# A change to a kernel

A Trainium2 kernel in raw Bass. Each change is traced through the code before it is run; then its result is given, and at the end why.

## The inputs

From the reference program:

~~~python
D_MODEL = 1024
BATCH = 1
SEQ = 1024
DEPTH = 1
CTX_LEN = 256
GRID_W = 64
D_MIX = D_MODEL
MLSTM_HEADS = 4
MLSTM_HEAD_DIM = D_MODEL // 8
D_MLSTM = MLSTM_HEADS * MLSTM_HEAD_DIM
FOURIER_GROUPS = 8
FOURIER_GROUP_DIM = (D_MIX - D_MLSTM) // FOURIER_GROUPS
D_FOURIER = FOURIER_GROUPS * FOURIER_GROUP_DIM
N_DIRS = 2
N_GATE_COLS = N_DIRS * 2 * MLSTM_HEADS
D_IN_PROJ = 4 * D_MLSTM + N_GATE_COLS + D_FOURIER
SPLITS = (2 * D_MLSTM, 3 * D_MLSTM, 4 * D_MLSTM, 4 * D_MLSTM + N_GATE_COLS)
CHUNK = 128
CONV_K = 3
N_EXPERTS = 64
TOP_K = 8
D_EXPERT = D_MODEL // 4
ROUTED_SCALE = 2.5
EXPERT_BLOCK = 128
DEEPNORM_ALPHA = (2.0 * DEPTH) ** 0.25
DEEPNORM_BETA = (8.0 * DEPTH) ** -0.25
LN_EPS = 1e-5
kernel_name = "hybrid_mlstm_fourier_moe_diffusion_block"
_drawn_inputs = setup_inputs
def setup_inputs(seed: int = 0) -> dict:
    key = jax.random.key(seed)
    ks = jax.random.split(key, 24)
    def nrm(k, shape, scale):
        return scale * jax.random.normal(k, shape, jnp.float32)
    f_bias = jnp.linspace(3.0, 6.0, MLSTM_HEADS, dtype=jnp.float32)
    gate_b = jnp.stack([nrm(ks[9], (DEPTH, N_DIRS, MLSTM_HEADS), 0.1),
                        f_bias + nrm(ks[10], (DEPTH, N_DIRS, MLSTM_HEADS), 0.1)], axis=2)
    return {
        "x": nrm(ks[0], (BATCH, SEQ, D_MODEL), 1.0),
        "c": nrm(ks[1], (BATCH, D_MODEL), 1.0),
        "ctx": nrm(ks[2], (BATCH, CTX_LEN, D_MODEL), 1.0),
        "c_ctx": nrm(ks[3], (D_MODEL,), 1.0),
        "w_ada": nrm(ks[4], (DEPTH, D_MODEL, 6 * D_MODEL), 0.5 * D_MODEL ** -0.5),
        "b_ada": nrm(ks[5], (DEPTH, 6 * D_MODEL), 0.02),
        "w_in": nrm(ks[6], (DEPTH, D_MODEL, D_IN_PROJ), D_MODEL ** -0.5),
        "conv_w": nrm(ks[7], (DEPTH, CONV_K, CONV_K, 2 * D_MLSTM), 1.0 / CONV_K),
        "conv_b": nrm(ks[8], (DEPTH, 2 * D_MLSTM), 0.02),
        "gate_b": gate_b,
        "head_g": 1.0 + nrm(ks[11], (DEPTH, D_MLSTM), 0.02),
        "w_out": nrm(ks[12], (DEPTH, D_MIX, D_MODEL), DEEPNORM_BETA * D_MIX ** -0.5),
        "ln1_g": 1.0 + nrm(ks[13], (DEPTH, D_MODEL), 0.02),
        "ln1_b": nrm(ks[14], (DEPTH, D_MODEL), 0.02),
        "w_router": nrm(ks[15], (DEPTH, D_MODEL, N_EXPERTS), D_MODEL ** -0.5),
        "router_bias": nrm(ks[16], (DEPTH, N_EXPERTS), 0.01),
        "w_expert_gu": nrm(ks[17], (DEPTH, N_EXPERTS, D_MODEL, 2 * D_EXPERT), D_MODEL ** -0.5),
        "w_expert_down": nrm(ks[18], (DEPTH, N_EXPERTS, D_EXPERT, D_MODEL), DEEPNORM_BETA * D_EXPERT ** -0.5),
        "w_shared_gu": nrm(ks[19], (DEPTH, D_MODEL, 2 * D_EXPERT), D_MODEL ** -0.5),
        "w_shared_down": nrm(ks[20], (DEPTH, D_EXPERT, D_MODEL), DEEPNORM_BETA * D_EXPERT ** -0.5),
        "ln2_g": 1.0 + nrm(ks[21], (DEPTH, D_MODEL), 0.02),
        "ln2_b": nrm(ks[22], (DEPTH, D_MODEL), 0.02),
    }
def setup_inputs(seed=0):
    import zlib
    import numpy as np
    out = dict(_drawn_inputs(seed))
    spreads = {}
    factors = {'ctx': 7.257,
     'c_ctx': 5.605,
     'conv_b': 8.0,
     'head_g': 33.219,
     'ln2_g': 7.511,
     'ln2_b': 7.771}
    for name, (base, spread) in spreads.items():
        noise = np.random.default_rng([zlib.crc32(name.encode()), seed]).standard_normal(out[name].shape)
        drawn = base * np.exp(spread * noise) if base else spread * noise
        out[name] = __import__('jax').numpy.asarray(drawn.astype(out[name].dtype))
    for name, factor in factors.items():
        out[name] = (out[name] * factor).astype(out[name].dtype)
    return out
~~~

## The kernel

This version passes the check below. Parts that the changes do not touch are left out, as marked.

~~~python
from contextlib import ExitStack
import numpy as np
import concourse.bass as bass
from concourse import mybir
P = 128
D = 1024
KT = D // P
SEQ = 1024
CTX = 256
NTC = CTX // P
NTX = SEQ // P
NT = NTC + NTX
# ... lines 13 to 17 left out
NE = 64
TOPK = 8
DE = 256
XW = D + NE
MAXB = P
NBUF = 2
WE = KT * 2 * DE + (DE // P) * D
# ... lines 25 to 39 left out
I32 = mybir.dt.int32
# ... lines 41 to 49 left out
def constant_tiles():
# ... lines 51 to 68 left out
    for b in range(2):
        s = slice(b * g, (b + 1) * g)
# ... lines 71 to 75 left out
    half = np.where(n == SEQ // 4, 0.5, 1.0)[:, None]
    dft = np.zeros((SEQ // 4 + 1, 2 * NEV + 2 * NOD), np.float32)
    dft[:, 0:NEV] = half * np.cos(ev)
    dft[:, NEV:2 * NEV] = np.sin(ev)
    dft[:, 2 * NEV:2 * NEV + NOD] = np.cos(od)
    dft[0:SEQ // 4, 2 * NEV + NOD:] = (half * np.sin(od))[1:]
    return c, np.ascontiguousarray(dft)
def build(nc, a, out):
    ctx = ExitStack()
    with ctx:
        def sb(name, cols, dt=F32, parts=P):
            return ctx.enter_context(nc.sbuf_tensor(name, [parts, cols], dt))
# ... lines 88 to 92 left out
        cst = sb("cst", C_END)
        A0, B0, C0, D0 = 0, 10240, 19496, 40000
        arena_base = (nc.sbuf_base + 31) // 32 * 32
        arena = sb("arena", ARENA)
# ... lines 97 to 102 left out
        ccol = sb("ccol", 16)
        silc = sb("silc", 16)
        modc = sb("modc", 2 * 16)
        convw = sb("convw", 8 * 9)
        convb = sb("convb", 8)
        gateb = sb("gateb", 2)
        stats = sb("stats", 12)
        mv = sb("mv", 2 * NT)
        veps = sb("veps", NT)
        rstd = sb("rstd", NT)
        mprev = sb("mprev", NT + 1)
        COL = sb("COL", NT * 24)
        dgl = sb("dgl", NT * 8)
        DEC = sb("DEC", NT * 8)
        den = sb("den", 4)
        rec = sb("rec", 4)
        idxg = sb("idxg", 2, U32)
        idxs = sb("idxs", 2, U32)
        ysum, ymean, yvar = (sb(n_, NTX) for n_ in ("ysum", "ymean", "yvar"))
        zrow = sb("zrow", P, parts=RP)
        hst = sb("hst", 24)
        hmv = sb("hmv", 64)[:, :].rearrange("p (b h n) -> p b h n", b=8, h=4)
        hveps = sb("hveps", 32)[:, :].rearrange("p (b h) -> p b h", b=8)
        hrstd = sb("hrstd", 32)[:, :].rearrange("p (b h) -> p b h", b=8)
        hbias = sb("hbias", 32)[:, :].rearrange("p (b h) -> p b h", b=8)
        mvj = sb("mvj", 4)[:, :].rearrange("p (b n) -> p b n", b=2)
        mvk = sb("mvk", 4)[:, :].rearrange("p (b n) -> p b n", b=2)
        def overlay(name, o, cols, dt):
            return nc.alloc_sbuf_tensor_at(name, [P, cols], dt, offset=arena_base + 4 * o)
# ... lines 132 to 168 left out
        def row(i):
            return arena[:, (D0, D0 + NR, D0 + 2 * NR, C0 + 17536, C0 + 17536 + NR)[i]:(D0, D0 + NR, D0 + 2 * NR, C0 + 17536, C0 + 17536 + NR)[i] + NR]
        Ra, Rf, Rl, Rb, Rm = (row(i)[0:RP] for i in range(5))
        Ri, Rw, Re = Ra, Rl, Rb
        colsA, colsB = row(1)[0:GP], row(2)[0:RP]
# ... lines 174 to 195 left out
        KC = KB + 8 * 512
        m8 = at(KC, 64)
        s8 = at(KC + 64, 64)
        ssum = at(KC + 128, 8)
        cnt, nbf, bend, bbase, zr, n2 = (at(KC + 136 + 64 * i, 64) for i in range(6))
        cnti = arena[:, KC + 520:KC + 584].bitcast(I32)
        p8 = at(KC + 584, 64)
        b8 = at(KC + 648, 64)
        s8i = arena[:, KC + 712:KC + 776].bitcast(I32)
        b8i = arena[:, KC + 776:KC + 840].bitcast(I32)
        ebc, xid, lastp = (at(KC + 840 + i, 1) for i in range(3))
        filled, nfill = (at(KC + 844 + 64 * i, 64) for i in range(2))
        trows = [arena[0:1, KC + 1024 + P * i:KC + 1024 + P * i + P] for i in range(4)]
        NOH = 3
        onehot = overlay("onehot", C0, NOH * 2 * TOPK * P, mybir.dt.float16)[:, :].rearrange("p (b v k n) -> p b v k n", b=NOH, v=2, k=TOPK)
        oneP, oneB = onehot[:, :, 0], onehot[:, :, 1]
        counting = overlay("counting", C0 + 16384, 2 * P + 512 + NE, F32R)
        lt_r, ones_r = counting[:, 0:P], counting[:, P:2 * P]
# ... lines 214 to 221 stand in the diff
        hTL = overlay("shared_hT", C0 + 3584, 1024, F32R)[:, :].rearrange("p (v b k n) -> p v b k n", v=2, b=2, k=2)
        hTLh, hTLl = hTL[:, 0], hTL[:, 1]
        wsgu = at(A0 + 2048, 4096)
        wsguh, wsgul = (overlay(f"shared_gu_{v}", o, 4096, F32R) for v, o in (("high", A0 + 6144), ("low", A0 + 2048)))
        wsd = at(B0, 2048)
        wsdh, wsdl = (overlay(f"shared_down_{v}", o, 2048, F32R) for v, o in (("high", A0), ("low", B0)))
        tlow = [overlay(f"t_low{i}", C0 + 8192 + 4096 * i, 4096, F32R)[:, :].rearrange("p (k n) -> p k n", k=4) for i in range(2)]
        thigh = [overlay(f"t_high{i}", o, 1024, F32R)[:, :].rearrange("p (k n) -> p k n", k=8) for i, o in enumerate((C0 + 19008, B0 + 2048))]
        wsplit = overlay("split_weights", A0, 4 * WE, F32R)
        xg = at(4 * WE, 2 * XW).rearrange("p (b n) -> p b n", b=2)
        MX = 4 * WE + 2 * XW
        xh = overlay("split_rows", MX, 4 * 1024 + 4 * P, F32R)
        xTh = [xh[:, 2048 * i:2048 * i + 1024] for i in range(2)]
        xTl = [xh[:, 2048 * i + 1024:2048 * i + 2048] for i in range(2)]
        hTh, hTl = xh[:, 4096:4096 + 2 * P], xh[:, 4096 + 2 * P:4096 + 4 * P]
        sg, hx = (at(MX + 4096 + 4 * P + 512 * i, 512).rearrange("p (b n) -> p b n", b=2) for i in range(2))
        raw = overlay("raw_weights", D0 - WE, 2 * WE, F32)
        assert MX + 4096 + 4 * P + 1024 <= D0 - WE
        yB = at(D0 + 6144, 2048).rearrange("p (b n) -> p b n", b=2)
        gcol = sb("gcol", 2)
        g2B, lg2, lb2 = (at(D0 - WE + i * 1024, 1024) for i in range(3))
        z_full = [at(D0 - WE + 3072, 1024), at(A0 + 4096, 1024)]
        zsplit = overlay("split_results", A0, 4 * 1024, F32R)
        zh = [zsplit[:, 2048 * i:2048 * i + 1024] for i in range(2)]
        zl = [zsplit[:, 2048 * i + 1024:2048 * i + 2048] for i in range(2)]
        alphaI = at(A0 + 5120, P)
        squares = [at(A0 + 6144 + 1024 * i, 1024) for i in range(2)]
        yres = [at(4 * WE + 1024 * i, 1024) for i in range(6)] + [at(MX + 4096 + 4 * P, 1024), at(MX + 4096 + 4 * P + 1024, 1024)]
        assert 4 * WE + 6 * 1024 <= MX + 4096 and MX + 4096 + 4 * P + 2048 <= D0 - WE
        x1_in = [at(D0 - WE + 4096 + 1024 * i, 1024) for i in range(6)] + [at(A0 + 8192 + 1024 * i, 1024) for i in range(2)]
        hot = overlay("token_onehots", D0 - WE + 10240, 2 * SEQ, F32R)[:, :].rearrange("p (b j n) -> p b j n", b=2, j=NTX)
        YBANKS = (psum[:, 2 * 512:4 * 512], psY, psum[:, 0:1024])
        x1_dram = nc.dram_tensor("x1_rows", [SEQ, D], F32, kind="Internal").ap()
        t_dram = nc.dram_tensor("t_rows", [SEQ, XW], F32, kind="Internal").ap()
        y_dram = nc.dram_tensor("sum_rows", [SEQ, D], F32, kind="Internal").ap()
        spare = nc.dram_tensor("spare_rows", [NBUF, D], F32, kind="Internal").ap()
        grow = nc.dram_tensor("modulation_rows", [4, D], F32, kind="Internal").ap()
        job_rows = nc.dram_tensor("job_rows", [2, NT, 2 * HEADS * P], F32, kind="Internal").ap()
        def cols(t, o, n):
# ... lines 261 to 266 stand in the diff
            return (s, NTC - 1 - s) if s < NTC else (s, NTC + NT - 1 - s)
        QKJOBS = [(c, part) for c in range(8) for part in range(3 if c >= 4 else 2)]
        JOBS = [(s, d, tiles_of(s)[d]) for s in range(NT) for d in range(2)]
        NJ = len(JOBS)
        POOL_GAINS = 6
        MASK_READY, WT_READY, SLOTS_READY, EB_READY, IDX_READY = range(1, 6)
        FIRSTX = 2 * NTC
        HTILES = [t - NTC for s, d, t in JOBS[FIRSTX + NTX:]]
        PIECES = [(m, h) for m in (2, 3, 4, 5) for h in range(2)]
        ROWBANKS = ((6, 7), (0, 1), (2, 3), (6, 7))
        SUM_BEHIND = (2, 4, 5, 7)
        XG = [t // 2 for t in range(NT)]
        YG = [0, 1, 2, 2, 3, 3, 3, 3]
        GATEPARTS = [(CTX, CTX + 512, 512), (CTX + 512, CTX, 512), (0, 0, CTX)]
        PROJ = [psN, psY, psX] + [psY if j % 2 else psN for j in range(3, NTX)]
        MIXBANKS = (0, 7)
        GROUPS = [(0, 2), (2, 4), (6, 4)]
        AB_DONE_0, FOURIER_MM_0, QK_DONE_0 = 8, 17, 33
# ... lines 285 to 293 left out
        S = sem
        @block.sync
        def _(sp):
            sp.dma_start(ccol[:, :], a["cc"]).then_inc(S("c_in"), 16)
            for m in range(2):
                sp.dma_start(rows01[m], a["b_ada"][0:1, m * D:(m + 1) * D].to_broadcast([2, D])).then_inc(S("b_in"), 16)
# ... lines 300 to 302 left out
            def load_ada(m, h):
                sp.dma_start(ada[m][:, 4 * h:4 * h + 4, :], drows(a["w_ada"], m * D, (m + 1) * D)[:, 4 * h:4 * h + 4, :]).then_inc(S(f"ada_in{2 * m + h}"), 16)
# ... lines 305 to 313 left out
            def load_piece(i):
# ... lines 315 to 317 left out
                sp.dma_start(piece[i % 2], drows(a["w_ada"], m * D, (m + 1) * D)[:, 4 * h:4 * h + 4, :]).then_inc(S(f"piece_in{i % 2}"), 16)
# ... lines 319 to 321 left out
            for g in range(3):
                sp.dma_start(mrows[g], a["b_ada"][0:1, (g + 2) * D:(g + 3) * D]).then_inc(S("brow_in"), 16)
# ... lines 324 to 327 left out
            sp.dma_start(mrows[3], a["b_ada"][0:1, 5 * D:6 * D]).then_inc(S("brow_in"), 16)
            for i in range(2, 8):
                load_piece(i)
            sp.dma_start(wqk, drows(a["w_qk"], 0, D)).then_inc(S("wqk_in"), 16)
# ... lines 332 to 365 left out
            sp.dma_start(g1B, grow[0:1, :].to_broadcast([P, D])).then_inc(S("rows1_in"), 16)
            sp.dma_start(lg1, a["ln1_g"].to_broadcast([P, D])).then_inc(S("rows1_in"), 16)
            sp.dma_start(lb1, a["ln1_b"].to_broadcast([P, D])).then_inc(S("rows1_in"), 16)
            sp.wait_ge(S("mix_ready"), NTX)
            sp.dma_start(sh2B, grow[1:2, :].to_broadcast([P, D])).then_inc(S("rows1_in"), 16)
            sp.dma_start(sc2B, grow[2:3, :].to_broadcast([P, D])).then_inc(S("rows1_in"), 16)
            def store_tile(j):
                sp.wait_ge(S("ln_ready"), j + 1)
                sp.dma_start(t_dram[P * j:P * j + P, 0:D], lnt[:, j % 2, :]).then_inc(S(f"t_out{j % 2}"), 16)
# ... lines 375 to 387 left out
            def expert_rows(e):
                return slice(e * P, e * P + P) if isinstance(e, int) else bass.ds(e * P, P)
            def expert_of(o):
                return sp.value_load(cols(tbl, o + T_X, 1), min_val=0, max_val=NE - 1)
            def load_gu(e, i):
                sp.dma_start(raw[:, WE * (1 - i):WE * (1 - i) + 4096], a["w_gu"][expert_rows(e), :], max_dma_last_dim=4 * D).then_inc(S(f"gu_in{i}"), 16)
# ... lines 394 to 402 left out
            sp.dma_start(t_dram[0:SEQ, D:XW].rearrange("(t p) n -> p t n", p=P), wt.rearrange("p (t n) -> p t n", t=8)).then_inc(S("pad_out"), 16)
            for j in range(NTX):
                if j == 3:
                    sp.wait_ge(S("gu_in0"), 16)
                    sp.sem_inc(S("gu_ready"), 1)
                    sp.wait_ge(S("dn_in0"), 16)
                    sp.sem_inc(S("dn_ready"), 1)
                if j == 6:
                    sp.wait_ge(S("sgu_done"), NTX)
                    sp.wait_ge(S("table_ready"), 1)
# ... lines 413 to 418 left out
            pairs_of = sp.value_load(pairs_rest[0:1, 1:2], min_val=TOPK // NBUF, max_val=NE // NBUF)
            with sp.Fori(1, pairs_of) as g:
                for i in range(NBUF):
# ... lines 422 to 426 left out
                    sp.sem_inc(S("gu_ready"), 1)
# ... lines 428 to 430 left out
                    sp.sem_inc(S("dn_ready"), 1)
            sp.wait_ge(S("gu_in1"), pairs_of * 16)
            sp.sem_inc(S("gu_ready"), 1)
            sp.wait_ge(S("dn_in1"), pairs_of * 16)
            sp.sem_inc(S("dn_ready"), 1)
            filled_of = sp.value_load(pairs_rest[0:1, 2:3], min_val=TOPK, max_val=NE)
            sp.wait_ge(S("lo_split"), filled_of * 6)
            sp.dma_start(g2B, grow[3:4, :].to_broadcast([P, D])).then_inc(S("tail_in"), 16)
# ... lines 439 to 442 left out
            sp.dma_start(lg2, a["ln2_g"].to_broadcast([P, D])).then_inc(S("rows2_in"), 16)
            sp.dma_start(lb2, a["ln2_b"].to_broadcast([P, D])).then_inc(S("rows2_in"), 16)
            rest_of = sp.value_load(pairs_rest[0:1, 0:1], min_val=NE // 2 - 1, max_val=MAXB // 2 - 1)
# ... lines 446 to 458 left out
        def _(pool):
            def rstd_of(var_ready, v, col, done):
                pool.wait_ge(*var_ready)
                pool.tensor_scalar(veps[:, col:col + 1], v, EPS, None, ALU.add).then_inc(S("pool_step"), 1)
                n["p"] += 1
                pool.wait_ge(S("pool_step"), n["p"])
                pool.tensor_tensor(rstd[:, col:col + 1], veps[:, col:col + 1], cst[:, C_HALF:C_HALF + 1], ALU.pow).then_inc(S(done), 1)
# ... lines 466 to 485 left out
            def head_rstd(g):
                b = slice(2 * g, 2 * g + 2)
# ... lines 488 to 524 left out
            pool.memset(at(4 * WE, 2 * XW), 0.0).then_inc(S("prepared"), 1)
            for i in range(2):
                pool.dma_start(spare[i:i + 1, :], cst[0:1, 0:D]).then_inc(S(f"added{i}"), 16)
# ... lines 528 to 531 left out
            def gather(col, p, nth):
                pool.tensor_copy(idxg[:, p:p + 1], idxT[:, col]).then_inc(S("idx_copied"), 1)
                pool.wait_ge(S("idx_copied"), nth)
                pool.sem_inc(S("passed"), 1)
                pool.indirect_dma_start(out=xg[:, p], out_offset=None, in_=t_dram[:, :],
                                        in_offset=bass.IndirectOffsetOnAxis(ap=idxg[:, p:p + 1], axis=0),
                                        bounds_check=SEQ - 1, oob_is_err=False).then_inc(S(f"gathered{p}"), 16)
            def add_rows(b, p, nth, before):
                pool.wait_ge(S("m_y"), b + 2)
                pool.tensor_copy(idxs[:, p:p + 1], idxT[:, bass.ds(b, 1)]).then_inc(S("idx_copied"), 1)
                pool.wait_ge(S("idx_copied"), nth)
                pool.wait_ge(S(f"added{1 - p}"), before)
                pool.sem_inc(S("passed"), 1)
                pool.indirect_dma_start(out=y_dram[:, :], out_offset=bass.IndirectOffsetOnAxis(ap=idxs[:, p:p + 1], axis=0),
                                        in_=yB[:, p], in_offset=None, bounds_check=SEQ - 1, oob_is_err=False, compute_op=ALU.add).then_inc(S(f"added{p}"), 16)
            pool.wait_ge(S("prepared"), 1)
            gather(slice(0, 1), 0, 1)
            gather(slice(1, 2), 1, 2)
            for c in (2, 3, 4):
                pool.wait_ge(S("m_xb"), c - 1)
                gather(slice(c, c + 1), c % 2, c + 1)
            pool.wait_ge(S("table_ready"), 1)
            rest = pool.value_load(pairs_rest[0:1, 0:1], min_val=NE // 2 - 1, max_val=MAXB // 2 - 1)
            for i in range(2):
                pool.wait_ge(S(f"acc_out{i}"), 64)
            with pool.Fori(0, rest) as i:
                for p in range(2):
                    pool.wait_ge(S("m_xb"), 2 * i + (p + 4))
                    gather(bass.ds(2 * i + (p + 5), 1), 1 - p, 4 * i + (2 * p + 6))
# ... lines 561 to 565 left out
            pool.sem_inc(S("experts_done"), 1)
            for j in range(NTX):
                pool.wait_ge(S("y_mv"), NTX + j + 1)
                pool.tensor_scalar(veps[:, j:j + 1], yvar[:, j:j + 1], 1.0 / D, EPS, ALU.mult, ALU.add).then_inc(S("pool_step"), 1)
# ... lines 570 to 573 left out
        def _(act):
# ... lines 575 to 636 left out
            for r, (o0, o1, w) in enumerate(GATEPARTS):
                act.wait_ge(S("g_done"), r + 1)
                copy(Rf[0:4, o0:o0 + w], bank(r)[64:68, 0:w]).then_inc(S("rl_step"), 1)
                copy(Rf[32:36, o1:o1 + w], bank(r)[96:100, 0:w][:, ::-1]).then_inc(S("rl_step"), 1)
# ... lines 641 to 650 left out
            for t in range(NTC, NT):
# ... lines 652 to 654 left out
                if t == NTC + 3:
                    act.wait_ge(S("front_dve"), W_READY)
                    col_exp(row(1)[64:100], Rw)
                    act.wait_ge(S("front_dve"), E_READY)
                    act.wait_ge(S("rows_exp"), 2)
                    col_exp(row(2)[0:36], Re)
# ... lines 661 to 708 left out
            def w_high(par, chunks):
                for c in chunks:
                    copy(cols(wsplit, (1 - par) * (2 * WE) + 1024 * c, 1024), cols(raw, (1 - par) * WE + 1024 * c, 1024)).then_inc(S("hi_split"), 1)
# ... lines 712 to 741 left out
            act.wait_ge(S("table_ready"), 1)
            act.wait_ge(S("pad_out"), 16)
            act.wait_ge(S("gu_ready"), 1)
            w_high(0, range(2))
            shared_y(NTX - 3)
            shared_hT(NTX - 1)
            w_high(0, range(2, 4))
            shared_y(NTX - 2)
            act.wait_ge(S("dn_ready"), 1)
            w_high(0, range(4, 5))
            shared_y(NTX - 1)
            w_high(0, range(5, 6))
            def x_high(b, p):
                act.wait_ge(S("m_xt"), b + 1)
                if isinstance(b, int) and b == 1:
                    copy(xTh[p], psY).then_inc(S("m_xh"), 1)
                else:
                    copy(xTh[p], psum[:, 0:1024]).then_inc(S("m_xh"), 1)
            def h_high(b):
                act.wait_ge(S("m_ht"), b + 1)
                copy(hTh, bank(7)[:, 0:2 * P]).then_inc(S("m_hh"), 1)
            def y_evac(b, p):
                act.wait_ge(S("block_done"), b + 2)
                act.wait_ge(S(f"added{p}"), 8 * (b - p) + 16)
                copy(yB[:, p], psY).then_inc(S("m_y"), 1)
            def silu(b, p):
                act.wait_ge(S("m_gu"), b + 1)
                act.activation(sg[:, p], bank(3 + p)[:, 0:DE], ACT.Silu).then_inc(S("m_sg"), 1)
            act.sem_inc(S("m_y"), 1)
            x_high(0, 0)
            x_high(1, 1)
# ... lines 773 to 794 stand in the diff
                with act.If_ne(act.to_reg(first), 0):
# ... lines 796 to 810 stand in the diff
                act.wait_ge(S("z_ready"), b + 1)
                copy(zh[b], z_full[b]).then_inc(S("z_high"), 1)
            for j in range(NTX):
                y = YBANKS[j % 3]
                act.wait_ge(S("y_acc"), j + 1)
                act.activation(squares[j % 2], y, ACT.Copy, accum_out=ysum[:, j:j + 1]).then_inc(S("y_step"), 1)
                act.wait_ge(S("y_step"), 2 * j + 1)
                act.activation(ymean[:, j:j + 1], ysum[:, j:j + 1], ACT.Copy, scale=-1.0 / D).then_inc(S("y_step"), 1)
                act.wait_ge(S("y_step"), 2 * j + 2)
                act.activation(squares[j % 2], y, ACT.Square, bias=ymean[:, j:j + 1], accum_out=yvar[:, j:j + 1]).then_inc(S("y_mv"), 1)
        @block.tensor
        def _(pe):
            mm = pe.matmul
            pe.wait_ge(S("sil_ready"), 1)
            for m in range(2):
                for kc in range(8):
                    if kc % 4 == 0:
                        pe.wait_ge(S(f"ada_in{2 * m + kc // 4}"), 16)
# ... lines 829 to 922 left out
            for r, (o0, o1, w) in enumerate(GATEPARTS):
                for k in range(8):
                    ins = mm(bank(r)[0:GP, 0:w], wgate[:, k], uT[:, k, o0:o0 + w], start=(k == 0), stop=(k == 7))
# ... lines 926 to 971 left out
            def update(q, half, b):
                s, d, t = JOBS[q]
                for i in range(2):
                    h = 2 * half + i
# ... lines 976 to 1134 left out
            def x_transposes(b, p, landed):
                pe.wait_ge(S(f"gathered{p}"), landed)
# ... lines 1137 to 1142 left out
                for k in range(8):
                    ins = pe.transpose(bank(5 + k // 4 if isinstance(b, int) and b == 1 else k // 4)[:, P * (k % 4):P * (k % 4) + P], xg[:, p, 0:D][:, k::8], ident)
                ins.then_inc(S("m_xt"), 1)
            def part(par, low, o):
                return cols(wsplit, (1 - par) * (2 * WE) + (WE * low + o), 512)
            def gate_up(b, p, par, e):
                pe.wait_ge(S("m_xb"), b + 1)
                for k in range(8):
                    if k % 2 == 0:
                        pe.wait_ge(S("lo_split"), 6 * e + (k // 2 + 1))
                    xk, xl = (x[:, P * k:P * k + P] for x in (xTh[p], xTl[p]))
                    mm(bank(3 + p), xk, part(par, 0, 512 * k), start=(k == 0), stop=False)
                    mm(bank(3 + p), xk, part(par, 1, 512 * k), start=False, stop=False)
                    ins = mm(bank(3 + p), xl, part(par, 0, 512 * k), start=False, stop=(k == 7))
                ins.then_inc(S("m_gu"), 1)
# ... lines 1158 to 1162 left out
            def down(b, par, e, first=5):
                pe.wait_ge(S("m_hT"), b + 1)
                if first == 5:
                    pe.wait_ge(S("m_y"), b + 1)
                else:
                    pe.wait_ge(S("m_xb"), b + 2)
                pe.wait_ge(S("lo_split"), 6 * e + 6)
                for h in range(2):
                    for k in range(2):
                        hk, hl = (x[:, P * k:P * k + P] for x in (hTh, hTl))
                        o = 4096 + 1024 * k + 512 * h
                        mm(bank(first + h), hk, part(par, 0, o), start=(k == 0), stop=False)
                        mm(bank(first + h), hk, part(par, 1, o), start=False, stop=False)
                        ins = mm(bank(first + h), hl, part(par, 0, o), start=False, stop=(k == 1))
                ins.then_inc(S("block_done"), 1)
            def word(b):
                return word_of(pe, b)
            pe.wait_ge(S("table_ready"), 1)
            pe.sem_inc(S("block_done"), 1)
            x_transposes(0, 0, 16)
# ... lines 1183 to 1200 stand in the diff
            for j in range(NTX):
                y = [YBANKS[j % 3][:, 512 * h:512 * h + 512] for h in range(2)]
                if j >= 3:
                    pe.wait_ge(S("y_used"), j - 2)
                by_pe = j % 2 == 1
                if by_pe:
                    if j < 6:
                        pe.wait_ge(S("rows2_in"), 128)
                    else:
                        pe.wait_ge(S("tail_in"), 48)
                    pe.wait_ge(S("z_split"), 1)
                    for h in range(2):
                        mm(y[h], alphaI, x1_in[j][:, 512 * h:512 * h + 512], start=True, stop=False)
                for b in range(2):
                    pe.wait_ge(S("z_split"), b + 1)
                    for h in range(2):
                        mm(y[h], hot[:, b, j], zh[b][:, 512 * h:512 * h + 512], start=(b == 0 and not by_pe), stop=False)
                        mm(y[h], hot[:, b, j], zl[b][:, 512 * h:512 * h + 512], start=False, stop=False)
# ... lines 1219 to 1223 left out
        def _(dve):
            n = {"c": 0}
            def link(ins):
                n["c"] += 1
                ins.then_inc(S("dve_step"), 1)
                dve.wait_ge(S("dve_step"), n["c"])
            tt, ts, stt = dve.tensor_tensor, dve.tensor_scalar, dve.scalar_tensor_tensor
# ... lines 1231 to 1234 left out
            def norm(t):
                dve.wait_ge(S("rstd_ready"), t + 1)
                ts(xin[t], xin[t], mv[:, 2 * t:2 * t + 1], rstd[:, t:t + 1], ALU.subtract, ALU.mult).then_inc(S("xn_ready"), 1)
            def u_evac(g):
                t0, nt = GROUPS[g]
                w = 0 if g else 1
                for k in range(1, 8, 2):
                    dve.wait_ge(S("tr_done"), 8 * g + k + 1)
                    ts(uT[:, k, P * t0:P * (t0 + nt)], bank((8 * g + k) % 4)[:, 0:P * nt], modc[:, 16 + 2 * k + w:17 + 2 * k + w],
# ... lines 1244 to 1252 left out
            for v in range(2):
                dve.wait_ge(S("ada_mm"), v + 1)
                for h in range(2):
                    r01 = rows01[v][:, 512 * h:512 * h + 512]
                    ins = stt(r01, r01, float(v), bank(4 + 2 * v + h)[0:2, :], ALU.add, ALU.add)
# ... lines 1258 to 1269 left out
            def weigh_rows(i):
                g, half = i // 2, i % 2
                acc = wsum[g % 2]
                dve.wait_ge(S(f"piece_in{i % 2}"), 16 * (i // 2 + 1))
                if half:
# ... lines 1275 to 1277 left out
                for kc in range(4):
                    c = silc[:, 2 * (4 * half + kc):2 * (4 * half + kc) + 1]
                    src = piece[i % 2][:, kc, :]
                    ins = stt(acc, src, c, acc, ALU.mult, ALU.add) if half or kc else ts(acc, src, c, None, ALU.mult)
# ... lines 1282 to 1284 left out
            def modulation_row(g):
                dve.wait_ge(S("brow_in"), 64)
                dve.wait_ge(S("ada_mm"), ROW_MM_0 + g + 1)
                for h in range(2):
                    o = mrows[g][:, 512 * h:512 * h + 512]
                    ins = stt(o, o, 1.0 if g == 2 else 0.0, bank(ROWBANKS[g][h])[0:1, :], ALU.add, ALU.add)
# ... lines 1291 to 1330 left out
            for c in range(8):
# ... lines 1332 to 1335 left out
                for tap in range(9):
                    src = cbuf[c % 2][:, tap // 3:tap // 3 + 16, tap % 3:tap % 3 + 64]
                    w = convw[:, 9 * c + tap:9 * c + tap + 1]
                    ins = ts(cacc, src, w, None, ALU.mult) if tap == 0 else stt(cacc, src, w, cacc, ALU.mult, ALU.add)
                    if tap < 8 or c >= 4:
                        link(ins)
                if c >= 4:
                    if c >= 5:
                        dve.wait_ge(S("siluc_done"), c - 4)
                    for tap in range(3):
                        src = cbufc[:, tap:tap + 256]
                        w = convw[:, 9 * c + 3 + tap:9 * c + 4 + tap]
                        ins = ts(caccc, src, w, None, ALU.mult) if tap == 0 else stt(caccc, src, w, caccc, ALU.mult, ALU.add)
# ... lines 1349 to 1357 left out
            for r, (o0, o1, w) in enumerate(GATEPARTS):
                dve.wait_ge(S("g_done"), r + 1)
                ts(Ra[0:4, o0:o0 + w], bank(r)[0:4, 0:w], gateb[0:4, 0:1], None, ALU.add)
                ins = ts(Ra[32:36, o1:o1 + w], bank(r)[32:36, 0:w][:, ::-1], gateb[32:36, 0:1], None, ALU.add)
            link(ins)
            dve.wait_ge(S("rl_step"), RF_EVAC)
            ts(Rf, Rf, gateb[0:RP, 1:2], None, ALU.add).then_inc(S("front_dve"), 1)
            dve.wait_ge(S("rl_step"), RL_READY)
            link(stt(Rl, Rf, 0.0, Rl, ALU.min, ALU.subtract))
# ... lines 1367 to 1370 left out
            for s in range(NT):
                sl_ = slice(P * s, P * s + P)
# ... lines 1373 to 1381 left out
            stt(Re, Rb, -1.0, Rm, ALU.mult, ALU.subtract).then_inc(S("front_dve"), 1)
# ... lines 1383 to 1385 left out
            ts(Rm, Rm, -1.0, None, ALU.mult).then_inc(S("front_dve"), 1)
# ... lines 1387 to 1403 left out
            def weigh(x):
                dve.wait_ge(S("SD_done"), x + 1)
                dve.wait_ge(S("D_ready"), x + 1)
                stt(Dt[:, x % 2], bank(x % 2), KSCALE, Dt[:, x % 2], ALU.mult, ALU.mult).then_inc(S("P_ready"), 1)
# ... lines 1408 to 1432 left out
            for q, (s, d, t) in enumerate(JOBS):
# ... lines 1434 to 1444 left out
                for half in (1, 0):
                    for i in range(2):
                        h = 2 * half + i
                        dc = DEC[:, 8 * s + 4 * d + h:8 * s + 4 * d + h + 1]
                        ins = stt(Cst[:, d, h], Cst[:, d, h], dc, bank(6 if half else 7)[:, 256 * i:256 * i + VW], ALU.mult, ALU.add)
                    ins.then_inc(S("C_half"), 1)
                if x >= 0:
# ... lines 1452 to 1456 left out
                    link(stt(den4, num[:, :, :, DH], -1.0, e4, ALU.mult, ALU.max))
# ... lines 1458 to 1462 left out
                    else:
                        for h in range(4):
                            hh = H[:, c, P * h:P * h + P]
                            ins = stt(hh, num[:, h // 2, h % 2, 0:DH], rec[:, h:h + 1], hh, ALU.mult, ALU.add)
# ... lines 1467 to 1480 left out
            def residual(j):
# ... lines 1482 to 1486 left out
                stt(y, xres[:, j % 2], ALPHA, y, ALU.mult, ALU.add).then_inc(S("res_used"), 1)
                dve.wait_ge(S("res_used"), j + 1)
                moments(y, mvj[:, j % 2], "y_mv")
            def first_norm(j):
                y = ytmp[:, j % 2]
                dve.wait_ge(S("y_rstd"), j + 1)
                link(stt(y, y, mvj[:, j % 2, 0:1], lg1, ALU.subtract, ALU.mult))
                if j >= 2:
                    dve.wait_ge(S(f"x1_out{j % 2}"), 16 * (j // 2))
                link(stt(x1[:, j % 2], y, rstd[:, j % 2:j % 2 + 1], lb1, ALU.mult, ALU.add))
                moments(x1[:, j % 2], mvk[:, j % 2], "x1_mv", hst[:, 0:12])
            def second_norm(j):
# ... lines 1499 to 1502 left out
                link(stt(lnt[:, j % 2], x1[:, j % 2], mvk[:, j % 2, 0:1], sc2B, ALU.subtract, ALU.mult))
                stt(lnt[:, j % 2], lnt[:, j % 2], rstd[:, 2 + j % 2:3 + j % 2], sh2B, ALU.mult, ALU.add).then_inc(S("ln_ready"), 1)
            def shared_gu_low(c):
                dve.wait_ge(S("ws_hi"), c + 1)
                o = slice(1024 * c, 1024 * c + 1024)
                tt(wsgul[:, o], wsgu[:, o], wsguh[:, o].bitcast(F32), ALU.subtract).then_inc(S("ws_lo"), 1)
            def t_split(j):
                dve.wait_ge(S("t_high"), j + 1)
                dve.wait_ge(S("routed"), j + 1)
                o = slice(P * j, P * j + P)
# ... lines 1513 to 1550 left out
            ts(mask_r, rp, -BIG, None, ALU.is_equal).then_inc(S("route_step"), 1)
# ... lines 1552 to 1554 left out
            for c in range(2):
                dve.wait_ge(S("ws_hi"), c + 5)
                o = slice(1024 * c, 1024 * c + 1024)
# ... lines 1558 to 1562 left out
            link(ts(ssum, ssum, ROUTED, None, ALU.mult))
# ... lines 1564 to 1566 left out
            link(ts(cnti, bank(1)[:, 0:NE], float(P - 1), None, ALU.add))
            link(ts(cnti, cnti, 7, None, ALU.arith_shift_right))
            link(dve.tensor_copy(nbf, cnti))
            link(ts(nbf[:, 0:1], nbf[:, 0:1], 1.0, None, ALU.max))
            link(dve.tensor_tensor_scan(bend, nbf, zr, 0.0, ALU.add, ALU.add))
            link(tt(bbase, bend, nbf, ALU.subtract))
            link(ts(bbase, bbase, float(P), 1.0, ALU.mult, ALU.add))
# ... lines 1574 to 1578 left out
            link(ts(s8i, m8, -1.0, None, ALU.add))
            link(ts(b8i, s8i, 7, None, ALU.arith_shift_right))
            link(ts(s8i, s8i, P - 1, None, ALU.bitwise_and))
# ... lines 1582 to 1586 left out
            link(ts(filled, nbf, 1.0, None, ALU.min))
            link(dve.tensor_tensor_scan(nfill, filled, zr, 0.0, ALU.add, ALU.add))
            link(ts(lastp, bend[:, NE - 1:NE], -1.0, None, ALU.add))
            link(tt(lastp, lastp, cst[:, C_P:C_P + 1], ALU.min))
            link(ts(n2, bend, lastp, None, ALU.is_le))
            link(dve.tensor_reduce(ebc, n2, AX, ALU.add))
            link(ts(filled, nfill, cst[:, C_P:C_P + 1], None, ALU.is_le))
            link(dve.tensor_reduce(xid, filled, AX, ALU.add))
            ts(xid, xid, float(NE - 1), None, ALU.min).then_inc(S("route_step"), 1)
            rest_, pairs_, experts_ = (pairs_rest[:, i:i + 1] for i in range(3))
            link(ts(rest_, bend[0:1, NE - 1:NE], 1.0, None, ALU.add))
            link(ts(rest_, rest_, 1, None, ALU.arith_shift_right))
            link(ts(rest_, rest_, -1.0, None, ALU.add))
            link(ts(experts_, nfill[0:1, NE - 1:NE], 0.0, None, ALU.add))
            link(ts(pairs_, nfill[0:1, NE - 1:NE], 1.0, None, ALU.add))
            link(ts(pairs_, pairs_, 1, None, ALU.arith_shift_right))
            expert, first, ordinal, more_come = trows
            def table_experts():
                dve.wait_ge(S("route_mm"), POS_DONE_0 + 2)
                dve.tensor_copy(tbl[:, T_X:T_X + P], bank(1)[0:1, P:2 * P])
                link(dve.tensor_copy(expert, bank(1)[0:1, 0:P]))
                link(tt(first[:, 1:P], expert[:, 1:P], expert[:, 0:P - 1], ALU.not_equal))
                link(dve.memset(first[:, 0:1], 1.0))
            def table_words():
# ... lines 1611 to 1620 stand in the diff
                tt(oneP[:, j % NOH], iota.unsqueeze(1).to_broadcast([P, TOPK, P]),
                   p8[:, TOPK * j:TOPK * j + TOPK].unsqueeze(2).to_broadcast([P, TOPK, P]), ALU.is_equal)
                for k in range(TOPK):
                    q = TOPK * j + k
                    ins = ts(oneB[:, j % NOH, k], iota, b8[:, q:q + 1], cst[:, C_TOK + q:C_TOK + q + 1], ALU.is_equal, ALU.mult)
                ins.then_inc(S("onehot_ready"), 1)
            t_split(4)
            onehots(0)
            shared(3)
            shared_low(2)
            t_split(5)
            onehots(1)
            table_experts()
            onehots(2)
            shared(4)
            shared_low(3)
            t_split(6)
            onehots(3)
            table_words()
            onehots(4)
            shared(5)
            shared_low(4)
            t_split(7)
            onehots(5)
            onehots(6)
            shared(6)
            shared_low(5)
            onehots(7)
            dve.wait_ge(S("onehot_used"), NTX)
            link(ts(Ttmp, bank(2)[:, 0:P], 0.0, float(SEQ + 1), ALU.is_equal, ALU.mult))
            link(dve.memset(idxT[:, P:P + 3], SEQ))
            stt(idxT[:, 0:P], bank(2)[:, 0:P], -1.0, Ttmp, ALU.add, ALU.add).then_inc(S("route_step"), 1)
            dve.wait_ge(S("route_step"), IDX_READY)
# ... lines 1654 to 1665 stand in the diff
                    tt(xTl[p], psum[:, 0:1024], xTh[p].bitcast(F32), ALU.subtract).then_inc(S("m_xb"), 1)
            def h_low(b):
                dve.wait_ge(S("m_hh"), b + 1)
                tt(hTl, bank(7)[:, 0:2 * P], hTh.bitcast(F32), ALU.subtract).then_inc(S("m_hT"), 1)
            def w_low(e, par, chunks):
                for c in chunks:
                    dve.wait_ge(S("hi_split"), 6 * e + (c + 1))
                    high = cols(wsplit, (1 - par) * (2 * WE) + 1024 * c, 1024).bitcast(F32)
                    tt(cols(wsplit, (1 - par) * (2 * WE) + (WE + 1024 * c), 1024), cols(raw, (1 - par) * WE + 1024 * c, 1024), high,
                       ALU.subtract).then_inc(S("lo_split"), 1)
            def h_rows(b, p):
                dve.wait_ge(S("m_xb"), b + 1)
                dve.wait_ge(S("m_sg"), b + 1)
                stt(hx[:, p], bank(3 + p)[:, DE:2 * DE], gcol[:, p:p + 1], sg[:, p], ALU.mult, ALU.mult).then_inc(S("m_hx"), 1)
# ... lines 1680 to 1710 stand in the diff
            tt(z_full[0], psY, g2B, ALU.mult).then_inc(S("z_ready"), 1)
            token = den[:, 0:2]
            link(dve.tensor_copy(token, idxT[:, bass.ds(2 * rest, 2)]))
            for b in range(2):
                for j in range(NTX):
                    ins = ts(hot[:, b, j], iota, token[:, b:b + 1], -float(P * j), ALU.subtract, ALU.is_equal)
            link(ins)
            dve.wait_ge(S("block_done"), 2 * rest + 3)
            tt(z_full[1], psum[:, 0:1024], g2B, ALU.mult).then_inc(S("z_ready"), 1)
            link(ts(alphaI, ident, ALPHA, None, ALU.mult))
            def z_low(b):
                dve.wait_ge(S("z_high"), b + 1)
                tt(zl[b], z_full[b], zh[b].bitcast(F32), ALU.subtract).then_inc(S("z_split"), 1)
            def finish(i):
                y = YBANKS[i % 3]
                dve.wait_ge(S("y_mv"), NTX + i + 1)
                stt(yres[i], y, ymean[:, i:i + 1], lg2, ALU.add, ALU.mult).then_inc(S("y_used"), 1)
                dve.wait_ge(S("y_used"), i + 1)
                dve.wait_ge(S("y_rstd"), NTX + i + 1)
                stt(yres[i], yres[i], rstd[:, i:i + 1], lb2, ALU.mult, ALU.add).then_inc(S("out_ready"), 1)
            z_low(0)
            for j in range(NTX):
# ... lines 1733 to 1736 left out
                else:
# ... lines 1738 to 1742 left out
                    stt(y, x1_in[j], ALPHA, y, ALU.mult, ALU.add).then_inc(S("y_ready"), 1)
# ... lines 1744 to 1749 left out
def kernel(**inputs):
# ... lines 1751 to 1758 left out
    arrays = {
# ... lines 1760 to 1777 left out
        "w_dn": flat("w_expert_down")[0].reshape(NE * P, 2 * D),
# ... lines 1779 to 1787 left out
    out = nc.dram_tensor("out_0", (SEQ, D), F32, kind="ExternalOutput").ap()
    build(nc, aps, out)
    r = run_bass_kernel_spmd(nc, [feed], core_ids=[0])
    return r.results[0]["out_0"].reshape(1, SEQ, D)
~~~

## The check

Each version is built for the chip and then run in the instruction-level simulator with its race detector on. The run must end, and the outputs must be finite and agree with the reference within bounds. A version can fail by a data race, a semaphore race, a deadlock, NaN or inf, wrong values, a read of memory that it has not written, or a refusal by the build. The simulator fills memory that was never written with NaN and refuses most reads of bytes that still belong to an earlier tile.

## Change 1, to the kernel above

~~~diff
--- before.py
+++ after.py
@@ -214,8 +214,8 @@
         mask_r, mask_sum = counting[:, 2 * P:2 * P + 512], counting[:, 2 * P + 512:2 * P + 512 + NE]
         Ttmp = at(C0 + 16384, P)
         idxT = sb("idxT", P + 3, U32)
-        tbl = sb("tbl", 2 * P + 2, I32, parts=1)
-        T_WORD, T_X = 0, P + 2
+        tbl = sb("tbl", 2 * P + 2 + P // 2, I32, parts=1)
+        T_WORD, T_X, T_PAIR = 0, P + 2, 2 * P + 2
         pairs_rest = sb("pairs_rest", 3, I32, parts=1)
         sgL = at(C0 + 7256, 512).rearrange("p (b n) -> p b n", b=2)
         hxL = at(C0 + 3072, 512).rearrange("p (b n) -> p b n", b=2)
@@ -261,6 +261,14 @@
             return t[:, o:o + n] if isinstance(o, int) else t[:, bass.ds(o, n)]
         def word_of(engine, b):
             return engine.value_load(cols(tbl, b, 1), min_val=0, max_val=NE * P - 1)
+        def fields(w):
+            return (w >> 6) & 1, w & 63
+        def pair_of(engine, i):
+            w = engine.value_load(cols(tbl, i + T_PAIR, 1), min_val=0, max_val=(1 << 23) - 1)
+            o1 = w & 63
+            o2 = o1 + ((w >> 9) & 1)
+            o3 = o2 + ((w >> 10) & 1)
+            return ((w >> 6) & 1, o1), ((w >> 7) & 1, o2), ((w >> 8) & 1, o3), (w >> 11) & 63, (w >> 17) & 63
         def drows(w, n0, n1):
             return w.rearrange("(p k) n -> p k n", k=8)[:, :, n0:n1]
         def tiles_of(s):
@@ -773,22 +781,22 @@
             act.wait_ge(S("gu_ready"), 2)
             w_high(1, range(4))
             silu(0, 0)
-            def step(b, p, w0, w1):
+            def step(b, p, here, following):
                 h_high(b - 1)
-                if w0 is not None:
+                if here is not None:
                     y_evac(b - 2, p)
                 x_high(b + 1, 1 - p)
-                if w0 is None:
+                if here is None:
                     act.wait_ge(S("dn_ready"), 2)
                     w_high(1, range(4, 6))
                 else:
-                    with act.If_ne(act.to_reg((w0 >> 6) & 1), 0):
-                        act.wait_ge(S("dn_ready"), (w0 & 63) + 2)
+                    with act.If_ne(act.to_reg(here[0]), 0):
+                        act.wait_ge(S("dn_ready"), here[1] + 2)
                         act.sem_inc(S("passed"), 1)
-                        w_high(1 - (w0 & 1), range(4, 6))
-                first, par1 = (w1 >> 6) & 1, 1 - (w1 & 1)
+                        w_high(1 - (here[1] & 1), range(4, 6))
+                first, par1 = following[0], 1 - (following[1] & 1)
                 with act.If_ne(act.to_reg(first), 0):
-                    act.wait_ge(S("gu_ready"), (w1 & 63) + 2)
+                    act.wait_ge(S("gu_ready"), following[1] + 2)
                     act.sem_inc(S("passed"), 1)
                     w_high(par1, range(2))
                 silu(b, p)
@@ -796,15 +804,15 @@
                     w_high(par1, range(2, 4))
             def word(b):
                 return word_of(act, b)
-            step(1, 1, None, word(1))
+            step(1, 1, None, fields(word(1)))
+            act.wait_ge(S("table_ready"), 2)
             for i in range(2):
                 act.wait_ge(S(f"acc_out{i}"), 64)
             rest = act.value_load(pairs_rest[0:1, 0:1], min_val=NE // 2 - 1, max_val=MAXB // 2 - 1)
             with act.Fori(0, rest) as i:
-                w0, w1 = word(2 * i + 1), word(2 * i + 2)
-                step(2 * i + 2, 0, w0, w1)
-                w2 = word(2 * i + 3)
-                step(2 * i + 3, 1, w1, w2)
+                one, two, three = pair_of(act, i)[0:3]
+                step(2 * i + 2, 0, one, two)
+                step(2 * i + 3, 1, two, three)
             h_high(2 * rest + 1)
             act.wait_ge(S("block_done"), 2 * rest + 3)
             for b in range(2):
@@ -1183,18 +1191,18 @@
             x_transposes(1, 1, 16)
             gate_up(0, 0, 0, 0)
             pe.wait_ge(S("sy_act"), NTX)
-            def step(b, p, landed, w0, w1):
+            def step(b, p, landed, o0, o1):
                 h_transposes(b - 1, 1 - p)
                 x_transposes(b + 1, 1 - p, landed)
-                gate_up(b, p, w1 & 1, w1 & 63)
-                down(b - 1, w0 & 1, w0 & 63)
-            step(1, 1, 32, word(0), word(1))
+                gate_up(b, p, o1 & 1, o1)
+                down(b - 1, o0 & 1, o0)
+            step(1, 1, 32, word(0) & 63, word(1) & 63)
+            pe.wait_ge(S("table_ready"), 2)
             rest = pe.value_load(pairs_rest[0:1, 0:1], min_val=NE // 2 - 1, max_val=MAXB // 2 - 1)
             with pe.Fori(0, rest) as i:
-                w0, w1 = word(2 * i + 1), word(2 * i + 2)
-                step(2 * i + 2, 0, 16 * i + 32, w0, w1)
-                w2 = word(2 * i + 3)
-                step(2 * i + 3, 1, 16 * i + 48, w1, w2)
+                (_, o1), (_, o2), (_, o3) = pair_of(pe, i)[0:3]
+                step(2 * i + 2, 0, 16 * i + 32, o1, o2)
+                step(2 * i + 3, 1, 16 * i + 48, o2, o3)
             h_transposes(2 * rest + 1, 1)
             w0 = word(2 * rest + 1)
             down(2 * rest + 1, w0 & 1, w0 & 63, 0)
@@ -1611,10 +1619,23 @@
                 link(dve.tensor_tensor_scan(ordinal, first, zrow[0:1, :], 0.0, ALU.add, ALU.add))
                 link(ts(more_come, ordinal, nfill[0:1, NE - 1:NE], None, ALU.is_lt))
                 link(tt(first, first, more_come, ALU.mult))
-                link(stt(first, first, 64.0, ordinal, ALU.mult, ALU.add))
-                link(stt(first, expert, 128.0, first, ALU.mult, ALU.add))
-                link(ts(tbl[:, T_WORD:T_WORD + P], first, -1.0, None, ALU.add))
+                link(stt(more_come, first, 64.0, ordinal, ALU.mult, ALU.add))
+                link(stt(more_come, expert, 128.0, more_come, ALU.mult, ALU.add))
+                link(ts(tbl[:, T_WORD:T_WORD + P], more_come, -1.0, None, ALU.add))
                 link(dve.memset(tbl[:, P:P + 2], 0))
+            def table_pairs():
+                half = P // 2
+                pair = more_come[:, 0:half]
+                one = slice(1, P, 2)
+                link(stt(pair, first[:, one], 64.0, ordinal[:, one], ALU.mult, ALU.add))
+                link(stt(pair, ordinal[:, one], -512.0, pair, ALU.mult, ALU.add))
+                for row, weight in ((first, 128.0), (ordinal, -512.0)):
+                    link(stt(pair[:, 0:half - 1], row[:, 2:P:2], weight, pair[:, 0:half - 1], ALU.mult, ALU.add))
+                    link(stt(pair[:, 0:half - 1], row[:, 3:P:2], 2.0 * abs(weight), pair[:, 0:half - 1], ALU.mult, ALU.add))
+                link(stt(pair[:, 0:half - 1], expert[:, 3:P:2], 2048.0, pair[:, 0:half - 1], ALU.mult, ALU.add))
+                link(stt(pair[:, 0:half - 2], expert[:, 4:P:2], 131072.0, pair[:, 0:half - 2], ALU.mult, ALU.add))
+                link(ts(tbl[:, T_PAIR:T_PAIR + half], pair, -1.0, None, ALU.add))
+                dve.sem_inc(S("table_ready"), 1)
             def onehots(j):
                 if j >= NOH:
                     dve.wait_ge(S("onehot_used"), j - NOH + 1)
@@ -1654,12 +1675,13 @@
             dve.sem_inc(S("table_ready"), 1)
             shared(7)
             shared_low(6)
+            table_pairs()
             shared_low(7)
             def word(b):
                 return word_of(dve, b)
-            def x_low(b, p, w):
+            def x_low(b, p, col):
                 dve.wait_ge(S("m_xh"), b + 1)
-                dve.tensor_copy(gcol[:, p:p + 1], xg[:, p, D:XW][:, bass.ds((w >> 7) & 63, 1)])
+                dve.tensor_copy(gcol[:, p:p + 1], xg[:, p, D:XW][:, bass.ds(col, 1)])
                 if isinstance(b, int) and b == 1:
                     tt(xTl[p], psY, xTh[p].bitcast(F32), ALU.subtract).then_inc(S("m_xb"), 1)
                 else:
@@ -1680,31 +1702,31 @@
             w_low(0, 0, range(4))
             dve.wait_ge(S("sdown_done"), NTX)
             w_low(0, 0, range(4, 6))
-            x_low(0, 0, word(0))
-            x_low(1, 1, word(1))
+            x_low(0, 0, (word(0) >> 7) & 63)
+            x_low(1, 1, (word(1) >> 7) & 63)
             w_low(1, 1, range(4))
             h_rows(0, 0)
-            def step(b, p, w0, w1, w2):
+            def step(b, p, here, following, col):
                 h_low(b - 1)
-                x_low(b + 1, 1 - p, w2)
-                if w0 is None:
+                x_low(b + 1, 1 - p, col)
+                if here is None:
                     w_low(1, 1, range(4, 6))
                 else:
-                    with dve.If_ne(dve.to_reg((w0 >> 6) & 1), 0):
-                        w_low((w0 & 63) + 1, 1 - (w0 & 1), range(4, 6))
-                first, e1, par1 = (w1 >> 6) & 1, (w1 & 63) + 1, 1 - (w1 & 1)
+                    with dve.If_ne(dve.to_reg(here[0]), 0):
+                        w_low(here[1] + 1, 1 - (here[1] & 1), range(4, 6))
+                first, e1, par1 = following[0], following[1] + 1, 1 - (following[1] & 1)
                 with dve.If_ne(dve.to_reg(first), 0):
                     w_low(e1, par1, range(2))
                 h_rows(b, p)
                 with dve.If_ne(dve.to_reg(first), 0):
                     w_low(e1, par1, range(2, 4))
-            step(1, 1, None, word(1), word(2))
+            step(1, 1, None, fields(word(1)), (word(2) >> 7) & 63)
+            dve.wait_ge(S("table_ready"), 2)
             rest = dve.value_load(pairs_rest[0:1, 0:1], min_val=NE // 2 - 1, max_val=MAXB // 2 - 1)
             with dve.Fori(0, rest) as i:
-                w0, w1, w2 = word(2 * i + 1), word(2 * i + 2), word(2 * i + 3)
-                step(2 * i + 2, 0, w0, w1, w2)
-                w3 = word(2 * i + 4)
-                step(2 * i + 3, 1, w1, w2, w3)
+                one, two, three, col3, col4 = pair_of(dve, i)
+                step(2 * i + 2, 0, one, two, col3)
+                step(2 * i + 3, 1, two, three, col4)
             h_low(2 * rest + 1)
             dve.wait_ge(S("tail_in"), 16)
             dve.wait_ge(S("block_done"), 2 * rest + 2)
~~~

### Trace

1. Hunks in order.
 - `tbl` grows from 258 to 322 int32 on one partition. `T_PAIR` = 258.
 - `fields` and `pair_of` are added as register arithmetic.
 - ACT `step` takes (flag, ordinal) pairs. A `table_ready` >= 2 wait is added, and the loop reads one pair word.
 - PE gets the same: ordinals only, with the wait before the loop.
 - `table_words` now packs into `more_come` instead of `first`. `table_pairs` is new: it reads `first`, `ordinal` and `expert`, writes `more_come[0:64]` and `tbl[258:322]`, and increments `table_ready`.
 - DVE calls `table_pairs()` between `shared_low(6)` and `shared_low(7)`. `x_low` takes a column.
 - DVE `step` and its loop change like ACT's.

2. Word packing. Old: `first` = 64·first + ordinal, then + 128·expert, then − 1. New: the same three operations with `more_come` as destination. `more_come` was last read by `link(tt(first, first, more_come, ALU.mult))`, which is linked, so the overwrite is ordered. `tbl[0:128]` is unchanged, and `first` now keeps the gated flag.

3. Pair packing for entry i. Does it decode to words 2i+1 to 2i+4?
 - `one = slice(1, P, 2)` gives columns 1, 3, ..., 127: 64 elements, equal to `half`.
 - `2:P:2` gives 63 elements, `3:P:2` gives 63, and `4:P:2` gives 62. These match `half - 1`, `half - 1` and `half - 2`.
 - Sum: 64·f1 + o1 − 512·o1 + 128·f2 + 256·f3 − 512·o2 + 1024·o3 + 2048·x3 + 131072·x4 − 1. The loop's second weight is `2.0 * abs(weight)`, giving 256 and then 1024.
 - Regrouped: (o1−1) + 64·f1 + 128·f2 + 256·f3 + 512·(o2−o1) + 1024·(o3−o2) + 2048·x3 + 131072·x4.
 - `pair_of` takes bits 0-5, 6, 7, 8, 9, 10, 11-16 and 17-22. Every field agrees.

4. Can an ordinal difference leave 0..1? `ordinal` is the scan of `first` before the `more_come` product, so each step adds 0 or 1. Past the last block the expert is held by the clamp through `lastp`, so the raw flag is 0 there. The maximum ordinal is 64, so o−1 fits six bits. The differences fit one bit each.

5. Precision. The largest value is 63·131072 + 63·2048 + 2047 = 8388607 = 2^23 − 1, exactly the `max_val`. Partial sums reach about −65000 on the negative side before `1024·o3` is added. The Trainium skill says VectorE computes in fp32 and integers are exact below 2^24. All terms are integers, so nothing rounds.

6. Trips.
 - i = 0: one = word 1, two = word 2, three = word 3, and columns from words 3 and 4. The old DVE calls were step(2, 0, w1, w2, w3) and step(3, 1, w2, w3, w4). The new calls pass the same fields.
 - i = 20: words 41 to 44, entry 20 with odd column 41.
 - Last: 8192 assignments over 64 experts give at most 127 blocks, so `rest` is at most (128 >> 1) − 1 = 63 and i is at most 62. Entry 62 has columns 125, 126 and 127, while x4 would be column 128. The old code read `tbl[128]`, a zeroed word; the new entry has no x4 term, hence 0.
 - Entry 63 is negative but never loaded in a loop.

7. Prologue. ACT `step(1, 1, None, fields(word(1)))` gives bit 6 and the low six bits, as before. PE passes `word(0) & 63` and `word(1) & 63`, and parity `o & 1` equals `w & 1`. DVE passes `(word(2) >> 7) & 63`. After the loops the PE still reads `word(2 * rest + 1)`, whose table is intact.

8. Do `first`, `ordinal`, `expert` and `more_come` survive until `table_pairs`? They sit at KC+1024 to KC+1536, with KC = KB + 4096. The line defining KB is left out. What may be written after the first `table_ready`:
 - ACT `w_high(0, ...)`: words 2·WE = 12288 to 18432.
 - Gathers: 24576 to 26752.
 - `x_high`: within `split_rows`, 26752 to 31360.
 - SP weight loads into `raw` slot 1: from 33856, below 40000.
 - `yB` (46144 to 48192) by the last `shared_y` calls, behind `table_ready` >= 1, and by `y_evac`, inside the loop behind `table_ready` >= 2.
 
 ACT waits for `pad_out`, the store that reads `wt`, just before `w_high(0)`, which suggests the routing scratch lies in that half of `wsplit`. `thigh[1]` ends at 13312 and `onehot` starts at 19496. The 5632 words from KB to the end of `trows` fit between them only for KB from 13312 to 13864, putting `trows` at 18432 or above. ACT's last chunk ends at 18432. The low half from 18432 is written by DVE's own `w_low(0, 0, range(4))`, after `table_pairs`. The gap between `hTL`'s end at 24104 and `tlow[0]` at 27688 is only 3584 words. The printed layout gives no overwrite, though KB itself is unseen.

9. `nfill`, `p8` and the rest of KC..KC+1024 could be overwritten by ACT's chunk 5. Does `table_pairs` read them? Its operands are `first`, `ordinal`, `expert` and `pair`; `nfill` was used up in `table_words`. No stale read arises.

10. DVE ordering. The Trainium skill warns that VectorE's DRAIN does not make a read after write safe. Every operation in `table_pairs` is in `link`, which increments `dve_step` and waits for it. `dve.sem_inc(S("table_ready"), 1)` follows the last such wait, so it cannot precede the write. That also orders the reads of `trows` before `w_low`.

11. Semaphore `table_ready`. Both visible increments come from DVE in order. Waits for 1 (SP, Pool, ACT, PE) are met by the first and stay met. Waits for 2 need both. ACT, PE and DVE load pairs only after >= 2. SP reads only `T_X` = 130 to 257 and the prologue words lie in 0 to 127, disjoint from 258 to 321.

12. Deadlock? DVE reaches `table_pairs` after `shared(7)` and `shared_low(6)`, as before, and it adds no cross-engine wait. ACT and PE take the new wait after `step(1, ...)`. Their step-1 work needs DVE's `x_low` and `w_low`, which also follow `table_pairs`. DVE's own >= 2 wait is already met. No cycle.

13. Wait targets. ACT `here[1] + 2` equals the old `(w0 & 63) + 2`; DVE `following[1] + 1` equals the old e1; PE `6 * e + ...` uses the same ordinal. The semaphore counts behind these targets are unchanged.

14. Legality. The new operands are fp32 SBUF rows on one partition with step 2, and the output is int32 at an aligned offset. Loop variable `row` and `half` are local to `table_pairs`. `col` is masked to 0..63 and parity to 0..1, so dynamic slices stay inside `xg`'s 64 weight columns and `wsplit`. `tbl` grows by 256 bytes; the total cannot be formed.

15. Weighing. The riskiest access is the late read of `trows` after the first `table_ready`. ACT's overwrite ends at 18432, and DVE's own write there comes later, behind `link(ts(tbl[:, T_PAIR:T_PAIR + half], pair, -1.0, None, ALU.add))`. The remaining doubt is the unseen KB and how the builder takes the deeper register expressions. The forecast is a pass.

Verdict before the run: it passes the check (chance of passing: 87 in 100).

### Result

The version passed the check. It also gave the right result on a Trainium2 chip.

## Why change 1 passed

A near version failed with a data race:

~~~text
RaceCondition: Single-core race (core 0)
WRITE(split_weights_60) without proper synchronization with prior op READ(arena) which is DVE instruction #860, but this WRITE is only synchronized with DVE instructions through #859.
Prior Instruction I-6516 : DVE TensorScalarPtr wait:S[dve_step]>=318 out=[dt.int32@tbl_set+258:[[322, 1], [1, 64]]] in=[dt.float32@arena_set+18816:[[48192, 1], [1, 64]], -1] op0=AluOpType.add reverse0=False op1=AluOpType.bypass reverse1=False apply_transpose=False is_tensor_scalar_addr=False is_scalar_tensor_tensor=False is_tensor_tensor_scan=False negate_second_output=False  update:S[table_ready]++1
[cut]
~~~

From that version to this one:

~~~diff
--- before.py
+++ after.py
@@ -1627,13 +1627,14 @@
                 half = P // 2
                 pair = more_come[:, 0:half]
-                one, two = slice(1, P, 2), slice(2, P, 2)
+                one = slice(1, P, 2)
                 link(stt(pair, first[:, one], 64.0, ordinal[:, one], ALU.mult, ALU.add))
                 link(stt(pair, ordinal[:, one], -512.0, pair, ALU.mult, ALU.add))
-                for row, weight in ((first, 128.0), (ordinal, -512.0), (expert, 131072.0)):
-                    link(stt(pair[:, 0:half - 1], row[:, two], weight, pair[:, 0:half - 1], ALU.mult, ALU.add))
-                    if row is not expert:
-                        link(stt(pair[:, 0:half - 1], row[:, 3:P:2], 2.0 * abs(weight), pair[:, 0:half - 1], ALU.mult, ALU.add))
+                for row, weight in ((first, 128.0), (ordinal, -512.0)):
+                    link(stt(pair[:, 0:half - 1], row[:, 2:P:2], weight, pair[:, 0:half - 1], ALU.mult, ALU.add))
+                    link(stt(pair[:, 0:half - 1], row[:, 3:P:2], 2.0 * abs(weight), pair[:, 0:half - 1], ALU.mult, ALU.add))
                 link(stt(pair[:, 0:half - 1], expert[:, 3:P:2], 2048.0, pair[:, 0:half - 1], ALU.mult, ALU.add))
-                ts(tbl[:, T_PAIR:T_PAIR + half], pair, -1.0, None, ALU.add).then_inc(S("table_ready"), 1)
+                link(stt(pair[:, 0:half - 2], expert[:, 4:P:2], 131072.0, pair[:, 0:half - 2], ALU.mult, ALU.add))
+                link(ts(tbl[:, T_PAIR:T_PAIR + half], pair, -1.0, None, ALU.add))
+                dve.sem_inc(S("table_ready"), 1)
             def onehots(j):
                 if j >= NOH:
~~~

The weakest place is the reuse of the scratch rows. In `table_pairs`, `pair` is `more_come[:, 0:half]`. The message puts its read at `arena_set+18816`, which is `trows[3]`, so `trows` begins at 18432. With `WE` = 6144, chunk 0 of `w_low(0, 0, range(4))` writes `wsplit` from 2·6144 + 6144 = 18432 to 19456, over all four rows. It waits for `hi_split`, an ACT count that does not cover this read.

The near version ended with `ts(tbl[:, T_PAIR:T_PAIR + half], pair, -1.0, None, ALU.add).then_inc(S("table_ready"), 1)`. That advances no `dve_step`, and the only printed DVE wait on `table_ready` comes after `w_low(0, 0, range(4))`. The message names this read as DVE #860 and says the write is synchronized only through #859. The writer is likely that first `w_low` subtract; the message does not name its instruction.

The passing version has `link(ts(tbl[:, T_PAIR:T_PAIR + half], pair, -1.0, None, ALU.add))`, which waits for completion before `dve.sem_inc(S("table_ready"), 1)` and before any later DVE write. The rule that on DVE a same-engine read must be synchronized before an overlapping write comes from the message.

The packing holds too: expert column 4 comes from `expert[:, 4:P:2]`, and the maximum is 8388607, below 2^24. The near version took `expert[:, two]`, block 2's expert, for that field: likely wrong values, not run to that point.

The trace in hindsight. The forecast was right. Step 10 decided it: every vector operation in `table_pairs` is linked, which "also orders the reads of `trows` before `w_low`". Steps 3 and 5 close the packing, and step 6 the last entry.



Step 8 rested on the left-out line that defines KB. The message settles it: 18816 = KC + 1024 + 384, so KC = 17408 and KB = 13312, the low end of the range it derived, with `trows` at 18432 to 18944. ACT's last chunk ends exactly at 18432. The pass also settles the doubt over how the builder takes the deeper register expressions.

To carry over. When a late step reads scratch that a later write of the same engine covers through an overlay, check that its last read is waited for on a semaphore that engine itself waits on before that write, and not only signalled to others.
